# A change to a kernel

A Trainium2 kernel in Tile. Each change is traced through the code before it is run; then its result is given, and at the end why.

## The inputs

From the reference program:

~~~python
D_MODEL = 1024
BATCH = 1
SEQ = 1024
DEPTH = 2
N_AB_LAYERS = (DEPTH + 1) // 2
N_C_LAYERS = DEPTH // 2
RG_WIDTH = D_MODEL
RG_BLOCKS = 8
RG_BLOCK_DIM = RG_WIDTH // RG_BLOCKS
RG_CONV = 4
RG_C = 8.0
HG_WIDTH = D_MODEL
HG_HEAD_DIM = 128
HG_HEADS = HG_WIDTH // HG_HEAD_DIM
HG_CHUNK = 64
AB_IN_WIDTH = 2 * RG_WIDTH + 4 * HG_WIDTH
AB_MIX_WIDTH = RG_WIDTH + HG_WIDTH
AB_SPLITS = [RG_WIDTH, 2 * RG_WIDTH, 2 * RG_WIDTH + HG_WIDTH,
             2 * RG_WIDTH + 2 * HG_WIDTH, 2 * RG_WIDTH + 3 * HG_WIDTH]
RW_WIDTH = 2 * D_MODEL
RW_HEAD_DIM = 64
RW_HEADS = RW_WIDTH // RW_HEAD_DIM
RW_LORA = 64
RMS_EPS = 1e-6
GN_EPS = 64e-5
kernel_name = "hybrid_rglru_hgrn2_rwkv7_trunk"
_first_inputs = setup_inputs
_narrow_inputs = setup_inputs
~~~

The reference program's inputs, by name, type and shape:

~~~text
x: float32 [1, 1024, 1024]
ab_norm_g: float32 [1, 1024]
ab_w_in: float32 [1, 1024, 6144]
rg_conv_w: float32 [1, 4, 1024]
rg_conv_b: float32 [1, 1024]
rg_w_a: float32 [1, 8, 128, 128]
rg_b_a: float32 [1, 1024]
rg_w_x: float32 [1, 8, 128, 128]
rg_b_x: float32 [1, 1024]
rg_lambda: float32 [1, 1024]
hg_lb_logits: float32 [2, 1024]
hg_norm_g: float32 [1, 128]
ab_w_out: float32 [1, 2048, 1024]
c_norm_g: float32 [1, 1024]
c_mu: float32 [1, 6, 1024]
c_w_r: float32 [1, 1024, 2048]
c_w_k: float32 [1, 1024, 2048]
c_w_v: float32 [1, 1024, 2048]
c_w_g: float32 [1, 1024, 2048]
c_w0: float32 [1, 2048]
c_w1: float32 [1, 1024, 64]
c_w2: float32 [1, 64, 2048]
c_a0: float32 [1, 2048]
c_a1: float32 [1, 1024, 64]
c_a2: float32 [1, 64, 2048]
c_k_k: float32 [1, 2048]
c_k_a: float32 [1, 2048]
c_r_k: float32 [1, 32, 64]
c_lnx_g: float32 [1, 2048]
c_lnx_b: float32 [1, 2048]
c_w_o: float32 [1, 2048, 1024]
final_g: float32 [1024]
~~~

## The kernel

This version passes the check below. Parts that the changes do not touch are left out, as marked.

~~~python
import math
from contextlib import ExitStack
import concourse.bass as bass
import concourse.tile as tile
from concourse import mybir
from concourse.masks import make_identity
from concourse._compat import with_exitstack
F32 = mybir.dt.float32
F32R = mybir.dt.float32r
U32 = mybir.dt.uint32
AF = mybir.ActivationFunctionType
ALU = mybir.AluOpType
AX = mybir.AxisListType
PSUM = bass.MemoryType.PSUM
DRAM = bass.MemoryType.DRAM
P = 128
T = 1024
D = 1024
TH = 512
NK = D // P
NCH = TH // 64
NPAIR = 16
KAPPA = math.exp(-0.5)
@with_exitstack
def trunk_kernel(ctx: ExitStack, tc: tile.TileContext, I, out, dbg=None):
    nc = tc.nc
    V, S, G, PE = nc.vector, nc.scalar, nc.gpsimd, nc.tensor
    mult, add, sub = ALU.mult, ALU.add, ALU.subtract
    cp = ctx.enter_context(tc.tile_pool(name="cp", bufs=1))
    wp = ctx.enter_context(tc.tile_pool(name="wp", bufs=3))
    bigs = ExitStack()
    big = [bigs.enter_context(tc.tile_pool(name="big", bufs=16))]
    pp = [bigs.enter_context(tc.tile_pool(name="pp", bufs=1, space=PSUM))]
    nb_ = [dict(g=3, m=2, q=2, e=1)]
    dp = ctx.enter_context(tc.tile_pool(name="dp", bufs=1, space=DRAM))
    def bank(tag):
        return lambda name: pp[0].tile([P, 512], F32, tag=tag, bufs=nb_[0][tag], name=name)
    pg, pm, pe_, pq_, pb_, ps_, ph_, py_ = (bank(t) for t in "gmeqbshy")
    def after(later, earlier):
        tc.add_manual_dep(later.ins, earlier.ins.name,
                          mybir.DependencyInfo(mybir.DependencyClass.NoSync, mybir.DependencyReason.DATA),
                          reason="order of activation tables")
    setup = ExitStack()
    tp = setup.enter_context(tc.tile_pool(name="tp", bufs=1))
    ident = cp.tile([P, P], F32, name="ident")
    make_identity(nc, ident)
    onesr = cp.tile([P, P], F32R, name="onesr")
    bd = cp.tile([P, P], F32, name="bd")
    triu = cp.tile([P, P], F32, name="triu")
    rwm = cp.tile([P, P], F32, name="rwm")
    cols = cp.tile([P, 4], F32, name="cols")
# ... lines 52 to 55 left out
    sm64 = cp.tile([P, TH], F32, name="sm64")
# ... lines 57 to 60 left out
    strict = tp.tile([P, P], F32, name="strict")
    G.affine_select(out=strict, in_=triu, compare_op=ALU.is_ge, fill=0.0, base=-1,
                    pattern=[[1, P]], channel_multiplier=-1)
    G.affine_select(out=triu, in_=triu, compare_op=ALU.is_ge, fill=0.0, base=0,
                    pattern=[[1, P]], channel_multiplier=-1)
# ... lines 66 to 68 left out
    tmpc = tp.tile([P, P], F32, name="tmpc")
# ... lines 70 to 73 left out
    cent = cp.tile([P, P], F32, name="cent")
    V.scalar_tensor_tensor(cent, tmpc, -1.0 / 64, ident, op0=mult, op1=add)
    blk = tp.tile([P, P], F32, name="blk")
    G.memset(blk, 1.0)
    bd16 = cp.tile([P, P], F32, name="bd16")
    bd3 = blk.rearrange("p (b t) -> p b t", t=16)
    G.affine_select(out=bd16.rearrange("p (b t) -> p b t", t=16), in_=bd3, compare_op=ALU.is_ge, fill=0.0,
                    base=0, pattern=[[-16, 8], [0, 16]], channel_multiplier=1)
    G.affine_select(out=bd16.rearrange("p (b t) -> p b t", t=16), in_=bd16.rearrange("p (b t) -> p b t", t=16),
                    compare_op=ALU.is_ge, fill=0.0, base=15, pattern=[[16, 8], [0, 16]], channel_multiplier=-1)
    bmz2 = cp.tile([P, P], F32, name="bmz2")
# ... lines 85 to 94 left out
    for gi, grp in enumerate(groups):
        n = sum(r for _, r in grp)
        rows = tp.tile([P, P], F32, name=f"rows{gi}")
# ... lines 98 to 111 left out
        pt = cp.tile([P, P], F32, name=f"prm{gi}")
# ... lines 113 to 119 left out
    small = cp.tile([P, 12, 8], F32, name="small")
    e_, y_, y2, hh, sp8, spn8, q0, q1, lb, omlb, q2, q3 = (small[:, i, :] for i in range(12))
    S.activation(e_, lam, AF.Abs)
    S.activation(e_, e_, AF.Exp, scale=-1.0)
    V.tensor_scalar(y_, e_, 2.0, None, op0=add)
    V.reciprocal(y_, y_)
    V.tensor_tensor(y_, y_, e_, op=mult)
    V.tensor_tensor(y2, y_, y_, op=mult)
    V.tensor_scalar(hh, y2, 1.0 / 17, 1.0 / 15, op0=mult, op1=add)
    for c in (13, 11, 9, 7, 5, 3, 1):
        V.tensor_tensor(hh, hh, y2, op=mult)
        V.tensor_scalar(hh, hh, 1.0 / c, None, op0=add)
    V.tensor_tensor(hh, hh, y_, op=mult)
    V.tensor_scalar(q0, lam, -1.0, 0.0, op0=mult, op1=ALU.max)
    V.scalar_tensor_tensor(q0, hh, 2.0, q0, op0=mult, op1=add)
    V.tensor_scalar(sp8, q0, 8.0, None, op0=mult)
# ... lines 136 to 142 left out
    V.tensor_tensor(q3, q3, q2, op=add)
    V.reciprocal(q3, q3)
    V.tensor_tensor(lb, q2, q3, op=mult)
    V.tensor_scalar(omlb, lb, -1.0, 1.0, op0=mult, op1=add)
    eye = cp.tile([64, 16, 16], F32, name="eye")
# ... lines 148 to 150 left out
    bm64 = cp.tile([P, 64], F32, name="bm64")
    V.tensor_tensor(bm64, bd16[:, 0:64], bd16[:, 64:128], op=add)
    bmz = cp.tile([P, 32], F32, name="bmz")
# ... lines 154 to 156 left out
    kam1 = cp.tile([P, 16], F32, name="kam1")
    V.tensor_scalar(kam1, prm["c_k_a"], -1.0, 1.0, op0=mult, op1=add)
    y0d = dp.tile([16, P, T], F32, name="y0d")
    h1d = dp.tile([T, D], F32, name="h1d")
    u1d = dp.tile([2, P, NK, TH], F32, name="u1d")
    rd = dp.tile([2, NPAIR, P, TH], F32, name="rd")
    gd = dp.tile([2, NPAIR, P, TH], F32, name="gd")
    vd = dp.tile([2, NPAIR, P, TH], F32, name="vd")
    y1d = dp.tile([16, P, T], F32, name="y1d")
    cd = dp.tile([2, NPAIR, P, TH], F32, name="cd")
    ad = dp.tile([2, NPAIR, P, TH], F32, name="ad")
    def load_w(src, k, c, name):
        k2 = k // 2
        v = src.rearrange("(k p) c -> p k c", p=P)
        hs, ls = [], []
        for q in range(2):
            ks = slice(q * k2, (q + 1) * k2)
            st = wp.tile([P, k2, c], F32, tag="wst", bufs=2, name=f"wst_{name}")
            nc.sync.dma_start(st, v[:, ks])
            h, l = wsplit(st, k2, c, name)
            hs += [h[:, i] for i in range(k2)]
            ls += [l[:, i] for i in range(k2)]
        return hs, ls
    def wsplit(st, k2, c, name):
        h = wp.tile([P, k2, c], F32R, tag="wH", bufs=3, name=f"wH_{name}")
        l = wp.tile([P, k2, c], F32R, tag="wL", bufs=3, name=f"wL_{name}")
        S.copy(h, st)
        V.tensor_tensor(l, st, h.bitcast(F32), op=sub)
        return h, l
    def xtiles(name):
        return ([big[0].tile([P, TH], F32R, tag="xH", name=f"{name}H{k}") for k in range(NK)],
                [big[0].tile([P, TH], F32R, tag="xL", name=f"{name}L{k}") for k in range(NK)])
    def gemm(ps, w, xh, xl):
        h, l = w
        for k in range(NK):
            PE.matmul(ps, h[k], xh[k], start=(k == 0), stop=False)
            PE.matmul(ps, h[k], xl[k], start=False, stop=False)
            PE.matmul(ps, l[k], xh[k], start=False, stop=(k == NK - 1))
    def rms_rstd(pool, ss, n, width, name):
        v = pool.tile([P, n], F32, tag="rs_v", bufs=2, name=f"rsv_{name}")
        r = pool.tile([P, n], F32, tag="rs_r", bufs=2, name=f"rsr_{name}")
        t = pool.tile([P, n], F32, tag="rs_t", bufs=2, name=f"rst_{name}")
        V.tensor_scalar(v, ss, 1.0 / width, 1e-6, op0=mult, op1=add)
        S.activation(r, v, AF.Sqrt)
        V.reciprocal(r, r)
        V.tensor_tensor(t, r, r, op=mult)
        V.tensor_tensor(t, t, v, op=mult)
        V.tensor_scalar(t, t, -0.5, 1.5, op0=mult, op1=add)
        V.tensor_tensor(r, r, t, op=mult)
        return r
    def split(pool, x, shape, tag, name, bufs=2):
        h = pool.tile(shape, F32R, tag=tag + "h", bufs=bufs, name=f"{name}_h")
        l = pool.tile(shape, F32R, tag=tag + "l", bufs=bufs, name=f"{name}_l")
        S.copy(h, x)
        G.tensor_tensor(l, x, h.bitcast(F32), op=sub)
        return h, l
    def out_proj(hf, yd, W, finish):
# ... lines 214 to 218 left out
        for q in range(16):
            st = wp.tile([P, TH], F32, tag="wst", bufs=2, name="yst")
# ... lines 221 to 240 left out
    with tc.tile_pool(name="pre", bufs=1) as pre:
        for hf in range(2):
            ss = pre.tile([P, 4], F32, tag="ss", bufs=2, name=f"ss{hf}")
            xts = []
            for tb in range(4):
                xt = pre.tile([P, D], F32, tag="xt", bufs=6, name=f"xt{tb}")
                r0 = hf * TH + tb * P
                (nc.sync if tb % 2 else nc.scalar).dma_start(xt, x2[r0:r0 + P, :])
                jk = pre.tile([P, D], F32, tag="jk", bufs=2, name="jk")
# ... lines 250 to 266 left out
    w0 = l0.enter_context(tc.tile_pool(name="w0", bufs=1))
    def W0(tag, name=None, bufs=1, shape=(P, TH), dtype=F32):
        return w0.tile(list(shape), dtype, tag=tag, bufs=bufs, name=name or tag)
# ... lines 270 to 276 left out
    hg_state = {}
    def wblock(c0, name):
        return load_w(Win[:, c0:c0 + P], NK, P, name)
    def rg_block(n):
        wxa = wblock(n * P, "xa")
        wa = W0("wa", bufs=2, shape=(P, P))
# ... lines 283 to 305 left out
        for hf in range(2):
# ... lines 307 to 334 left out
            nc.sync.dma_start(y0d[n, :, hf * TH:(hf + 1) * TH], y)
    def hg_block(n):
        lbc, omc = lb[:, n:n + 1], omlb[:, n:n + 1]
        wf = wblock(3072 + n * P, "f")
# ... lines 339 to 384 left out
        for hf in range(2):
# ... lines 386 to 397 left out
            V.copy_predicated(sc.rearrange("p (b t) -> p b t", t=P),
                              triu.bitcast(U32).unsqueeze(1).broadcast_to([P, 4, P]),
                              psc.rearrange("p (b t) -> p b t", t=P))
            pkv = pq_("pkv")
            for b in range(4):
                bs = slice(b * P, (b + 1) * P)
                PE.matmul(pkv[:, bs], kt[:, bs], vt[:, bs], start=True, stop=True)
            po = pe_("po")
            for b in range(4):
                bs = slice(b * P, (b + 1) * P)
                first = hf == 0 and b == 0
                sm = None
# ... lines 410 to 413 left out
                if not first:
                    PE.matmul(po[:, bs], sm, qd[:, bs], start=False, stop=True)
                nst = W0("st", bufs=3, shape=(P, P))
                if first:
# ... lines 418 to 430 left out
            pvr = pm("pvr")
            PE.matmul(pvr, onesr, sqh, start=True, stop=False)
            PE.matmul(pvr, onesr, sql, start=False, stop=True)
            S.activation(sq, pvr, AF.Ln, scale=1.0 / P, bias=eps6)
            S.activation(sq, sq, AF.Exp, scale=-0.5)
            V.tensor_tensor(sq, po, sq, op=mult)
            y = W0("y", bufs=2)
            G.tensor_tensor(y, sq, sg, op=mult)
            nc.sync.dma_start(y0d[8 + n, :, hf * TH:(hf + 1) * TH], y)
    for n in range(8):
        rg_block(n)
        hg_block(n)
    l0.close()
    with tc.tile_pool(name="e0", bufs=1) as e0:
        for hf in range(2):
            ht = e0.tile([P, 4, D], F32, tag="ht", bufs=1, name=f"ht{hf}")
            for tb in range(4):
                r0 = hf * TH + tb * P
                nc.scalar.dma_start(ht[:, tb, :], x2[r0:r0 + P, :])
            def fin0(tb, cs, acc):
                V.tensor_tensor(ht[:, tb, cs], acc, ht[:, tb, cs], op=add)
            out_proj(hf, y0d, I["ab_w_out"][0], fin0)
            ss = e0.tile([P, 4], F32, tag="ss", bufs=2, name=f"ss1{hf}")
            for tb in range(4):
                r0 = hf * TH + tb * P
                nc.sync.dma_start(h1d[r0:r0 + P, :], ht[:, tb, :])
                jk = e0.tile([P, D], F32, tag="jk", bufs=2, name="jk")
                S.activation(jk, ht[:, tb, :], AF.Square, accum_out=ss[:, tb:tb + 1])
            rstd = rms_rstd(e0, ss, 4, D, f"h{hf}")
            hs = []
            for tb in range(4):
                hh_ = e0.tile([P, D], F32, tag="hs", bufs=4, name=f"hs{tb}")
                V.tensor_scalar(hh_, ht[:, tb, :], rstd[:, tb:tb + 1], None, op0=mult)
                hs.append(hh_)
            for k in range(NK):
                ps = pm("hT")
                for tb in range(4):
                    PE.transpose(ps[:, tb * P:(tb + 1) * P], hs[tb][:, k * P:(k + 1) * P], ident)
                uk = e0.tile([P, TH], F32, tag="uk", bufs=3, name="uk")
                S.activation(uk, ps, AF.Copy, scale=prm["c_norm_g"][:, k:k + 1])
                nc.sync.dma_start(u1d[hf, :, k, :], uk)
    if dbg is not None and "h1" in dbg:
        nc.sync.dma_start(dbg["h1"], h1d)
        return
    hr = (slice(0, 64), slice(64, 128))
    ur = (slice(64, 128), slice(0, 64))
    sper = cp.tile([P, NPAIR, 64], F32, name="sper")
    lor = []
    def shifted(pool, hf, k, tu="u", td="dl"):
        u = pool.tile([P, TH + 1], F32, tag=tu, bufs=2 if tu == "u" else 1, name="u")
        nc.sync.dma_start(u[:, 1:], u1d[hf, :, k, :])
        if hf == 0:
            G.memset(u[:, 0:1], 0.0)
        else:
            nc.sync.dma_start(u[:, 0:1], u1d[0, :, k, TH - 1:TH])
        dl = pool.tile([P, TH], F32, tag=td, bufs=1, name="dl")
        G.tensor_tensor(dl, u[:, 0:TH], u[:, 1:TH + 1], op=sub)
        return u[:, 1:TH + 1], dl
    def mix(x, u, dl, i, k, xh, xl):
        V.scalar_tensor_tensor(x, dl, prm["c_mu"][:, i * 8 + k:i * 8 + k + 1], u, op0=mult, op1=add)
        S.copy(xh, x)
        G.tensor_tensor(xl, x, xh.bitcast(F32), op=sub)
    with tc.tile_pool(name="gr", bufs=1) as gr:
        ws = []
        for w1 in ("c_w1", "c_a1"):
            hs, ls = [], []
            v = I[w1][0].rearrange("(k p) c -> p k c", p=P)
            for q in range(2):
                st = wp.tile([P, 4, P], F32, tag="wst", bufs=2, name="l1st")
                for d in range(2):
                    nc.sync.dma_start(st[:, :, d * 64:(d + 1) * 64], v[:, q * 4:q * 4 + 4])
                h = gr.tile([P, 4, P], F32R, name=f"{w1}h{q}")
                l = gr.tile([P, 4, P], F32R, name=f"{w1}l{q}")
                S.copy(h, st)
                V.tensor_tensor(l, st, h.bitcast(F32), op=sub)
                hs += [h[:, i] for i in range(4)]
                ls += [l[:, i] for i in range(4)]
            ws.append((hs, ls))
        for hf in range(2):
            pss = [pm("lora"), pm("lora")]
            for k in range(NK):
                u, dl = shifted(gr, hf, k)
                for j, i in ((0, 1), (1, 4)):
                    xh = gr.tile([P, TH], F32R, tag="lxh", bufs=2, name="lxh")
                    xl = gr.tile([P, TH], F32R, tag="lxl", bufs=2, name="lxl")
                    mix(gr.tile([P, TH], F32, tag="xm", bufs=2, name="xm"), u, dl, i, k, xh, xl)
                    h, l = ws[j]
                    PE.matmul(pss[j], h[k], xh, start=(k == 0), stop=False)
                    PE.matmul(pss[j], h[k], xl, start=False, stop=False)
                    PE.matmul(pss[j], l[k], xh, start=False, stop=(k == NK - 1))
            fl = gr.tile([P, TH], F32R, name=f"lorl{hf}")
            fs = []
            for j, act in ((0, AF.Tanh), (1, AF.Copy)):
                f = gr.tile([P, TH], F32, tag="lf", bufs=2, name="lf")
                S.activation(f, pss[j], act)
                fh = gr.tile([P, TH], F32R, name=f"lorh{hf}{j}")
                S.copy(fh, f)
                V.tensor_tensor(fl[hr[j]], f[hr[j]], fh[hr[j]].bitcast(F32), op=sub)
                fs.append(fh)
            lor.append((fs, fl))
        for j, W in ((0, I["c_w2"][0]), (1, I["c_a2"][0])):
            for q in range(4):
                st = wp.tile([P, 512], F32, tag="wst", bufs=2, name="l2st")
                for d in range(2):
                    nc.sync.dma_start(st[d * 64:(d + 1) * 64, :], W[:, q * 512:(q + 1) * 512])
                hl = wp.tile([P, 512], F32R, tag="wH", bufs=3, name="l2hl")
                S.copy(hl, st)
                h2 = wp.tile([P, 512], F32R, tag="wL", bufs=3, name="l2h")
                V.tensor_copy(h2[0:64], hl[0:64].bitcast(F32))
                V.tensor_tensor(h2[64:128], st[64:128], hl[64:128].bitcast(F32), op=sub)
                for pq in range(4):
                    p = q * 4 + pq
                    cs = slice(pq * P, (pq + 1) * P)
                    for hf in range(2):
                        ps = pg("lora2")
                        PE.matmul(ps, h2[:, cs], lor[hf][0][j], start=True, stop=False)
                        PE.matmul(ps, hl[hr[j], cs], lor[hf][1][hr[j]], start=False, stop=True)
                        o = gr.tile([P, TH], F32, tag="gro", bufs=3, name="gro")
                        S.activation(o, ps, AF.Sigmoid, bias=prm["c_w0" if j == 0 else "c_a0"][:, p:p + 1])
                        if j == 0:
                            o2 = gr.tile([P, TH], F32, tag="cum", bufs=2, name="cum")
# ... lines 552 to 555 left out
        for i, nm, W in ((5, "g", I["c_w_g"][0]), (0, "r", I["c_w_r"][0]), (3, "v", I["c_w_v"][0])):
            xs = []
            for hf in range(2):
                xh, xl = xtiles(nm)
                for k in range(NK):
                    u, dl = shifted(gr, hf, k)
                    x = gr.tile([P, TH], F32, tag="xm", bufs=2, name="xm")
                    mix(x, u, dl, i, k, xh[k], xl[k])
                xs.append((xh, xl))
            for p in range(NPAIR):
                w = load_w(W[:, p * P:(p + 1) * P], NK, P, nm)
                for hf in range(2):
                    ps = pg("gr")
                    gemm(ps, w, *xs[hf])
                    o = gr.tile([P, TH], F32, tag="gro", bufs=3, name="gro")
# ... lines 571 to 574 left out
                    else:
                        S.copy(o, ps)
                        nc.scalar.dma_start((rd if nm == "r" else vd)[hf, p], o)
    identr = cp.tile([P, P], F32R, name="identr")
    V.tensor_copy(identr, ident)
    id2r = cp.tile([P, 64], F32R, name="id2r")
    for h in range(2):
        V.tensor_copy(id2r[hr[h]], ident[hr[h], hr[h]])
    bigs.close()
    u1 = ctx.enter_context(ExitStack())
    big[0] = u1.enter_context(tc.tile_pool(name="big1", bufs=8))
    pp[0] = u1.enter_context(tc.tile_pool(name="pp1", bufs=1, space=PSUM))
    nb_[0] = dict(g=1, e=1, m=2, b=1, s=1, h=1, y=1)
    w1p = u1.enter_context(tc.tile_pool(name="w1", bufs=1))
    def W1(tag, bufs=1, shape=(P, TH), dtype=F32, name=None):
        return w1p.tile(list(shape), dtype, tag=tag, bufs=bufs, name=name or tag)
    def ch(t, w=64):
        return t.rearrange("p (c t) -> p c t", t=w)
    xkv = {}
    def stage_x(hf):
        xk = xtiles("xk")
        for k in range(NK):
            u, dl = shifted(w1p, hf, k, "lam", "sqa")
            mix(W1("ysq", name="xm"), u, dl, 2, k, xk[0][k], xk[1][k])
        xkv[hf] = xk
    tabs = S.preload_act_table_set("natural_log_exp_and_others")
    after(tabs, lact)
    def stage_g(u):
        hf, p = u["hf"], u["p"]
        cs = slice(p * P, (p + 1) * P)
        wk = load_w(I["c_w_k"][0][:, cs], NK, P, "k")
        pk = pg("pk")
        gemm(pk, wk, *xkv[hf])
        u["kr"] = W1("kr", bufs=3)
        S.copy(u["kr"], pk)
    def halves(tag, bufs, shape):
        return [W1(tag, bufs=bufs, shape=shape) for _ in range(2)]
    def stage_a(u):
        hf, p = u["hf"], u["p"]
        pv1 = slice(p, p + 1)
        kr = u["kr"]
        vb = W1("vb")
        nc.scalar.dma_start(vb, vd[hf, p])
        rt = W1("r")
        nc.scalar.dma_start(rt, rd[hf, p])
        cum = W1("cum")
        nc.scalar.dma_start(cum, cd[hf, p])
        a = W1("a")
        nc.scalar.dma_start(a, ad[hf, p])
        lamt = W1("lam", shape=(P, NCH, 65))
        G.memset(lamt[:, :, 0:1], 1.0)
        after(S.activation(lamt[:, :, 1:65], ch(cum), AF.Exp, scale=-KAPPA), tabs)
        lc = W1("lc", bufs=4, shape=(P, NCH))
        G.tensor_scalar(lc, lamt[:, :, 64], 1.0, None, op0=mult)
        li = cum
        S.activation(li, cum, AF.Exp, scale=KAPPA)
        k = W1("k", bufs=2)
        S.activation(k, a, AF.Identity, scale=prm["c_k_a"][:, pv1], bias=kam1[:, pv1])
        V.tensor_tensor(k, kr, k, op=mult)
        sq = W1("sqa")
        S.activation(sq, kr, AF.Square, scale=prm["c_k_k"][:, pv1])
        pn = pe_("pn")
        PE.matmul(pn, bd, sq, start=True, stop=True)
        V.tensor_scalar(sq, pn, 1e-24, None, op0=ALU.max)
        S.activation(sq, sq, AF.Ln)
        S.activation(sq, sq, AF.Exp, scale=-0.5)
        kk = kr
        V.scalar_tensor_tensor(kk, kr, prm["c_k_k"][:, pv1], sq, op0=mult, op1=mult)
        pt = W1("P", bufs=3, shape=(P, NCH, P))
        bk = W1("BK", bufs=2, shape=(P, NCH, P))
        V.scalar_tensor_tensor(pt[:, :, 0:64], ch(kk), -1.0, lamt[:, :, 0:64], op0=mult, op1=mult)
        V.tensor_tensor(pt[:, :, 64:128], ch(rt), lamt[:, :, 1:65], op=mult)
        G.tensor_tensor(kk, kk, a, op=mult)
        for h in range(2):
            G.tensor_tensor(bk[hr[h], :, h * 64:h * 64 + 64], ch(k)[hr[h]], ch(li)[hr[h]], op=mult)
            V.tensor_tensor(bk[hr[h], :, 64 - h * 64:128 - h * 64], ch(kk)[hr[h]], ch(li)[hr[h]], op=mult)
        V.scalar_tensor_tensor(rt, rt, prm["c_r_k"][:, pv1], k, op0=mult, op1=mult)
        pb = pe_("pb")
        PE.matmul(pb, bd, rt, start=True, stop=True)
        bv = W1("bv", bufs=4)
        V.tensor_tensor(bv, pb, vb, op=mult)
        am = halves("am", 6, (P, 2, 4, P))
        nd = dp.tile([NCH * 2 * 4160], F32, tag="nd", bufs=2, name="nd")
        ndw = nd.rearrange("(c h x) -> c h x", h=2, x=4160)
        for q in range(2):
            for h in range(2):
                pa = pm("pa")
                for c in range(4):
                    PE.matmul(pa[:, c * P:(c + 1) * P], bk[hr[h], q * 4 + c, :], pt[hr[h], q * 4 + c, :],
                              start=True, stop=True)
                V.tensor_tensor(am[q][:, h], pa.rearrange("p (c t) -> p c t", t=P),
                                rwm.unsqueeze(1).broadcast_to([P, 4, P]), op=mult)
                nc.sync.dma_start(
                    ndw[q * 4:q * 4 + 4, 1 - h, 0:4096].rearrange("c (m t) -> m c t", t=64), am[q][ur[h], h, :, 0:64])
        nb = W1("nb", shape=(64, 16, 16))
        nc.sync.dma_start(nb, nd.rearrange("(p x) -> p x", x=1040)[:, 0:1024].rearrange(
            "p (m s) -> p m s", s=64)[:, :, 0:16])
        pat = pm("pat")
        for c in range(NCH):
            for h in range(2):
                PE.matmul(pat[ur[h], c * 64:(c + 1) * 64], pt[hr[h], c, 0:64], ident[hr[h], hr[h]],
                          start=True, stop=True, tile_position=(hr[h].start, ur[h].start))
        atm = W1("atm", bufs=3, shape=(P, NCH, 64))
        S.copy(atm.rearrange("p c k -> p (c k)"), pat)
        bkt = W1("bkt", bufs=3, shape=(P, 2, NCH, 64))
        for h in range(2):
            pbt = pm("pbt")
            for c in range(NCH):
                PE.transpose(pbt[:, c * 64:(c + 1) * 64], bk[hr[h], c, :], ident[hr[h], hr[h]])
            S.copy(bkt[:, h].rearrange("p c d -> p (c d)"), pbt)
        u.update(pt=pt, am=am, bkt=bkt, atm=atm, bv=bv, nb=nb, lc=lc)
    def stage_b(u):
        am, nb = u["am"], u["nb"]
        vT = W1("vT")
        nc.scalar.dma_start(vT, vd[u["hf"], u["p"]])
        uv = halves("uv", 4, (P, 2, 4, 64))
        pvt = pb_("pvt")
        for c in range(NCH):
            for h in range(2):
                PE.matmul(pvt[hr[h], c * 64:(c + 1) * 64], vT[hr[h], c * 64:(c + 1) * 64], cent[hr[h], hr[h]],
                          start=True, stop=True, tile_position=(h * 64, h * 64))
        for q in range(2):
            for h in range(2):
                S.copy(uv[q][hr[h], h], pvt[hr[h], q * 256:(q + 1) * 256].rearrange("p (c v) -> p c v", v=64))
        pr0 = pb_("pr0")
        for c in range(NCH):
            for h in range(2):
                PE.matmul(pr0[ur[h], c * 64:(c + 1) * 64], am[c // 4][hr[h], h, c % 4, 0:64],
                          uv[c // 4][hr[h], h, c % 4, :], start=True, stop=True,
                          tile_position=(hr[h].start, ur[h].start))
        rs = W1("rs", bufs=2, shape=(P, NCH, 64))
        S.copy(rs.rearrange("p c v -> p (c v)"), pr0)
        xd = dp.tile([NCH, P, 16], F32, tag="xd", bufs=2, name="xd")
        xi = W1("xi", bufs=2, shape=(64, 16, 16))
        G.tensor_scalar(xi, eye, 1.0, None, op0=mult)
        tmp = W1("itmp", shape=(64, 64))
        for m in range(0, 15):
            w = 15 - m
            n = m + 1
            t3 = tmp[:, 0:n * w].rearrange("p (i t) -> p i t", t=w)
            V.tensor_tensor(t3, xi[:, 0:n, m:m + 1].broadcast_to([64, n, w]),
                            nb[:, m:m + 1, m + 1:16].broadcast_to([64, n, w]), op=mult)
            V.tensor_tensor(xi[:, 0:n, m + 1:16], xi[:, 0:n, m + 1:16], t3, op=add)
        nc.sync.dma_start(xd.rearrange("c (k i) t -> (c k) i t", i=16), xi)
        yq = W1("yq", shape=(P, NCH, 2, 16))
        for d in range(2):
            nc.sync.dma_start(yq[:, :, d], xd.rearrange("c r t -> r c t"))
        xt = W1("xt", bufs=2, shape=(P, NCH, 64))
        G.tensor_tensor(xt.rearrange("p c (a x) -> p c a x", a=2),
                        yq.rearrange("p c d t -> p c (d t)").unsqueeze(2).broadcast_to([P, NCH, 2, 32]),
                        bm64.rearrange("p (a x) -> p a x", a=2).unsqueeze(1).broadcast_to([P, NCH, 2, 32]), op=mult)
        yt = W1("yt", shape=(P, NCH, 32))
        V.transpose(yt.rearrange("p c t -> p (c t)"), yq.rearrange("p c d t -> p (c d t)"))
        quads = [(h, b, slice(ur[h].start + b * 32, ur[h].start + b * 32 + 32)) for h in range(2) for b in range(2)]
        px = pb_("px")
        for c in range(NCH):
            for h, b, rq in quads:
                r16 = slice(rq.start, rq.start + 16)
                PE.matmul(px[rq, c * 32:c * 32 + 32], am[c // 4][r16, h, c % 4, b * 32:b * 32 + 32], yt[r16, c, :],
                          start=True, stop=True, tile_position=(rq.start, rq.start))
        x1 = W1("x1", shape=(P, NCH, 32))
        V.tensor_tensor(x1, px[:, 0:256].rearrange("p (c t) -> p c t", t=32),
                        bmz.unsqueeze(1).broadcast_to([P, NCH, 32]), op=mult)
        px2 = pb_("px2")
        for c in range(NCH):
            for h, b, rq in quads:
                PE.matmul(px2[rq, c * 64:c * 64 + 64], x1[rq, c, :], xt[rq, c, :], start=True, stop=True,
                          tile_position=(rq.start, rq.start))
        V.tensor_tensor(xt.rearrange("p c t -> p (c t)"), px2, xt.rearrange("p c t -> p (c t)"), op=add)
        x1 = W1("x1", shape=(P, NCH, 32))
        for h in range(2):
            r0 = ur[h].start
            V.transpose(x1[r0:r0 + 32].rearrange("p c t -> p (c t)"), xt[r0:r0 + 32, :, 0:32])
        pl = pb_("pl")
        for c in range(NCH):
            for h in range(2):
                r0 = ur[h].start
                ra, rb = slice(r0, r0 + 32), slice(r0 + 32, r0 + 64)
                PE.matmul(pl[rb, c * 32:c * 32 + 32], am[c // 4][ra, h, c % 4, 32:64], x1[ra, c, :],
                          start=True, stop=True, tile_position=(r0, r0 + 32))
        for h in range(2):
            rb = slice(ur[h].start + 32, ur[h].start + 64)
            S.copy(x1[rb].rearrange("p c t -> p (c t)"), pl[rb, 0:256])
        pl2 = pb_("pl2")
        for c in range(NCH):
            for h in range(2):
                r0 = ur[h].start
                ra, rb = slice(r0, r0 + 32), slice(r0 + 32, r0 + 64)
                PE.matmul(pl2[ra, c * 32:c * 32 + 32], x1[rb, c, :], xt[rb, c, 32:64], start=True, stop=True,
                          tile_position=(r0 + 32, r0))
        for h in range(2):
            ra = slice(ur[h].start, ur[h].start + 32)
            S.copy(xt[ra, :, 32:64], pl2[ra, 0:256].rearrange("p (c t) -> p c t", t=32))
        u.update(xt=xt, uv=uv, rs=rs)
    def stage_s(u):
        hf, p = u["hf"], u["p"]
        xt, lc, pt, am, bkt, atm, uv, rs = (u[n_] for n_ in ("xt", "lc", "pt", "am", "bkt", "atm", "uv", "rs"))
        def cs(c):
            return slice(c * 64, c * 64 + 64)
        p1 = ps_("p1")
        for c in range(NCH):
            for h in range(2):
                PE.matmul(p1[ur[h], cs(c)], xt[ur[h], c, :], atm[ur[h], c, :], start=True, stop=True,
                          tile_position=(ur[h].start, ur[h].start))
        t1 = W1("t1", shape=(P, NCH, 64))
        S.copy(t1.rearrange("p c k -> p (c k)"), p1)
        p0 = ps_("p0")
        for c in range(NCH):
            for h in range(2):
                PE.matmul(p0[ur[h], cs(c)], xt[ur[h], c, :], rs[ur[h], c, :], start=True, stop=True,
                          tile_position=(ur[h].start, ur[h].start))
        for q in range(2):
            V.tensor_copy(uv[q][ur[0], 0], p0[ur[0], q * 256:(q + 1) * 256].rearrange("p (c v) -> p c v", v=64))
            S.copy(uv[q][ur[1], 1], p0[ur[1], q * 256:(q + 1) * 256].rearrange("p (c v) -> p c v", v=64))
        p2 = ps_("p2")
        mi = PE.matmul(p2, identr, id2r.unsqueeze(1).broadcast_to([P, NCH, 64]), start=True, stop=False,
                       skip_group_check=True)
        for c in range(NCH):
            for h in range(2):
                m_ = PE.matmul(p2[hr[h], cs(c)], t1[ur[h], c, :], bkt[ur[h], h, c, :], start=False, stop=True,
                               tile_position=(ur[h].start, hr[h].start), skip_group_check=True)
                after(m_, mi)
        gm = W1("gm", shape=(P, NCH, 64))
        S.copy(gm.rearrange("p c k -> p (c k)"), p2)
        p3 = ps_("p3")
        for c in range(NCH):
            for h in range(2):
                PE.matmul(p3[hr[h], cs(c)], t1[ur[h], c, :], am[c // 4][ur[h], h, c % 4, 64:128], start=True,
                          stop=True, tile_position=(ur[h].start, hr[h].start))
        rp = W1("rp", shape=(P, NCH, 64))
        V.tensor_tensor(rp, p3.rearrange("p (c t) -> p c t", t=64), pt[:, :, 64:128], op=add)
        ph = ph_("ph")
        f = [None, None]
        for c in range(NCH):
            for h in range(2):
                m_ = PE.matmul(ph[hr[h], cs(c)], bkt[:, h, c, :], uv[c // 4][:, h, c % 4, :], start=(c == 0),
                               stop=False, skip_group_check=True)
                if c == 0:
                    f[h] = m_
                else:
                    after(m_, f[h])
        sts = W1("sts", bufs=2, shape=(P, NCH, 64))
        st = None if hf == 0 else sper[:, p, :]
        sl = []
        for c in range(NCH):
# ... lines 820 to 823 left out
            if st is not None:
                for h in range(2):
                    PE.matmul(ph[hr[h], cs(c)], gm[hr[h], c, :], st[hr[h], :], start=False, stop=True,
                              tile_position=(hr[h].start, hr[h].start), skip_group_check=True)
            nst = sper[:, p, :] if last else sts[:, c, :]
            V.tensor_scalar(nst, ph[:, cs(c)], lc[:, c:c + 1], None, op0=mult)
            st = nst
        py = py_("py")
        f = [None, None]
        for c in range(NCH):
            for h in range(2):
                m_ = PE.matmul(py[hr[h], cs(c)], uv[c // 4][:, h, c % 4, :], am[c // 4][:, h, c % 4, 64:128],
                               start=(c == 0), stop=False, skip_group_check=True)
                if c == 0:
                    f[h] = m_
                else:
                    after(m_, f[h])
        for c in range(NCH):
            if sl[c] is not None:
                for h in range(2):
                    PE.matmul(py[hr[h], cs(c)], sl[c][hr[h], :], rp[hr[h], c, :], start=False, stop=True,
                              tile_position=(hr[h].start, hr[h].start), skip_group_check=True)
        ysb = W1("ysb", bufs=2)
        S.copy(ysb, py)
        u["py"] = ysb
    def stage_n(u):
        hf, p = u["hf"], u["p"]
        pv1 = slice(p, p + 1)
        ysb = u["py"]
        gt = W1("gt")
        nc.scalar.dma_start(gt, gd[hf, p])
# ... lines 855 to 857 left out
        PE.matmul(pvr, bd, ysq, start=True, stop=True)
        S.activation(ysq, pvr, AF.Ln, scale=1.0 / 64, bias=epsgn)
        S.activation(ysq, ysq, AF.Exp, scale=-0.5)
        V.tensor_tensor(ysq, ysb, ysq, op=mult)
        V.scalar_tensor_tensor(ysq, ysq, prm["c_lnx_g"][:, pv1], u["bv"], op0=mult, op1=add)
        V.scalar_tensor_tensor(gt, ysq, prm["c_lnx_b"][:, pv1], gt, op0=add, op1=mult)
        nc.sync.dma_start(y1d[p, :, hf * TH:(hf + 1) * TH], gt)
    units = [dict(hf=hf, p=p) for hf in range(2) for p in range(NPAIR)]
    n = len(units)
# ... lines 867 to 880 left out
    big[0] = ctx.enter_context(tc.tile_pool(name="big2", bufs=16))
    pp[0] = ctx.enter_context(tc.tile_pool(name="pp2", bufs=1, space=PSUM))
    nb_[0] = dict(g=4)
    with tc.tile_pool(name="fp", bufs=1) as fp:
        fgb = fp.tile([P, D], F32, name="fgb")
        nc.sync.dma_start(fgb, I["final_g"].rearrange("(o d) -> o d", o=1).broadcast_to([P, D]))
        for hf in range(2):
            ht = fp.tile([P, 4, D], F32, tag="hf", bufs=2, name="hf")
            nc.scalar.dma_start(ht, h1d[hf * TH:(hf + 1) * TH, :].rearrange("(b p) d -> p b d", p=P))
            def fin1(tb, c_, acc):
                V.tensor_tensor(ht[:, tb, c_], acc, ht[:, tb, c_], op=add)
            out_proj(hf, y1d, I["c_w_o"][0], fin1)
            ss = fp.tile([P, 4], F32, tag="ssf", bufs=2, name="ssf")
            for tb in range(4):
                jk = fp.tile([P, D], F32, tag="jk", bufs=2, name="jkf")
                S.activation(jk, ht[:, tb, :], AF.Square, accum_out=ss[:, tb:tb + 1])
            rstd = rms_rstd(fp, ss, 4, D, f"f{hf}")
            for tb in range(4):
                V.scalar_tensor_tensor(ht[:, tb, :], ht[:, tb, :], rstd[:, tb:tb + 1], fgb, op0=mult, op1=mult)
                r0 = hf * TH + tb * P
                nc.sync.dma_start(out[0, r0:r0 + P, :], ht[:, tb, :])
_INS = ["x", "ab_norm_g", "ab_w_in", "rg_conv_w", "rg_conv_b", "rg_w_a", "rg_b_a", "rg_w_x", "rg_b_x",
        "rg_lambda", "hg_lb_logits", "hg_norm_g", "ab_w_out", "c_norm_g", "c_mu", "c_w_r", "c_w_k", "c_w_v",
        "c_w_g", "c_w0", "c_w1", "c_w2", "c_a0", "c_a1", "c_a2", "c_k_k", "c_k_a", "c_r_k", "c_lnx_g",
        "c_lnx_b", "c_w_o", "final_g"]
_OUTS = [((1, 1024, 1024), "float32")]
def kernel(**inputs):
# ... lines 908 to 911 left out
    from concourse.bass_utils import run_bass_kernel_spmd as _run
    nc = _bacc.Bacc("TRN2", target_bir_lowering=False, num_devices=1)
    arrays, args = {}, {}
    for name in _INS:
        a = _np.ascontiguousarray(inputs[name])
        arrays[f"in_{name}_dram"] = a
        args[name] = nc.dram_tensor(f"in_{name}_dram", a.shape, _mybir.dt.from_np(a.dtype), kind="ExternalInput").ap()
    shape, dtype = _OUTS[0]
    o = nc.dram_tensor("out_0_dram", shape, _mybir.dt.from_np(_np.dtype(dtype)), kind="ExternalOutput").ap()
    with _tile.TileContext(nc, schedule_with_timeline_sim=True) as tc:
        trunk_kernel(tc, args, o)
    r = _run(nc, [arrays], core_ids=[0])
    return r.results[0]["out_0_dram"]
~~~

## The check

Each version is built for the chip and then run in the instruction-level simulator with its race detector on. The run must end, and the outputs must be finite and agree with the reference within bounds. A version can fail by a data race, a semaphore race, a deadlock, NaN or inf, wrong values, a read of memory that it has not written, or a refusal by the build. The simulator fills memory that was never written with NaN and refuses most reads of bytes that still belong to an earlier tile. Tile gives a tile its slot at its first write; tiles of one tag take their slots in the order in which the code first writes them, while other ready work may be reordered; a deadlock over slots is found when the kernel is built.

## Change 1, to the kernel above

~~~diff
--- before.py
+++ after.py
@@ -590,6 +590,8 @@
         return w1p.tile(list(shape), dtype, tag=tag, bufs=bufs, name=name or tag)
     def ch(t, w=64):
         return t.rearrange("p (c t) -> p c t", t=w)
+    def eo(t):
+        return t.rearrange("p (g e t) -> p g e t", e=2, t=64)
     xkv = {}
     def stage_x(hf):
         xk = xtiles("xk")
@@ -640,14 +642,16 @@
         S.activation(sq, sq, AF.Exp, scale=-0.5)
         kk = kr
         V.scalar_tensor_tensor(kk, kr, prm["c_k_k"][:, pv1], sq, op0=mult, op1=mult)
-        pt = W1("P", bufs=3, shape=(P, NCH, P))
+        pt = W1("P", bufs=3, shape=(P, 16, 64))
         bk = W1("BK", bufs=2, shape=(P, NCH, P))
-        V.scalar_tensor_tensor(pt[:, :, 0:64], ch(kk), -1.0, lamt[:, :, 0:64], op0=mult, op1=mult)
-        V.tensor_tensor(pt[:, :, 64:128], ch(rt), lamt[:, :, 1:65], op=mult)
+        lam2 = lamt.rearrange("p (g e) t -> p g e t", e=2)
+        for e in range(2):
+            V.scalar_tensor_tensor(pt[:, 1 - e:8:2], eo(kk)[:, :, e], -1.0, lam2[:, :, e, 0:64], op0=mult, op1=mult)
+        V.tensor_tensor(pt[:, 8:16], ch(rt), lamt[:, :, 1:65], op=mult)
         G.tensor_tensor(kk, kk, a, op=mult)
-        for h in range(2):
-            G.tensor_tensor(bk[hr[h], :, h * 64:h * 64 + 64], ch(k)[hr[h]], ch(li)[hr[h]], op=mult)
-            V.tensor_tensor(bk[hr[h], :, 64 - h * 64:128 - h * 64], ch(kk)[hr[h]], ch(li)[hr[h]], op=mult)
+        bk4 = bk.rearrange("p (g e) (j t) -> p g (e j) t", e=2, j=2)
+        G.tensor_tensor(bk4[:, :, 0:4:3], eo(k), eo(li), op=mult)
+        V.tensor_tensor(bk4[:, :, 1:3], eo(kk), eo(li), op=mult)
         V.scalar_tensor_tensor(rt, rt, prm["c_r_k"][:, pv1], k, op0=mult, op1=mult)
         pb = pe_("pb")
         PE.matmul(pb, bd, rt, start=True, stop=True)
@@ -655,54 +659,55 @@
         V.tensor_tensor(bv, pb, vb, op=mult)
         am = halves("am", 6, (P, 2, 4, P))
         nd = dp.tile([NCH * 2 * 4160], F32, tag="nd", bufs=2, name="nd")
-        ndw = nd.rearrange("(c h x) -> c h x", h=2, x=4160)
+        ndw = nd.rearrange("(g h e x) -> g h e x", h=2, e=2, x=4160)
         for q in range(2):
             for h in range(2):
                 pa = pm("pa")
                 for c in range(4):
-                    PE.matmul(pa[:, c * P:(c + 1) * P], bk[hr[h], q * 4 + c, :], pt[hr[h], q * 4 + c, :],
-                              start=True, stop=True)
+                    i = q * 4 + c
+                    PE.matmul(pa[:, c * P:(c + 1) * P], bk[hr[h], i, :],
+                              pt[hr[h], i ^ 1:i + 9:8 + i - (i ^ 1)], start=True, stop=True)
                 V.tensor_tensor(am[q][:, h], pa.rearrange("p (c t) -> p c t", t=P),
                                 rwm.unsqueeze(1).broadcast_to([P, 4, P]), op=mult)
-                nc.sync.dma_start(
-                    ndw[q * 4:q * 4 + 4, 1 - h, 0:4096].rearrange("c (m t) -> m c t", t=64), am[q][ur[h], h, :, 0:64])
+                for e in range(2):
+                    nc.sync.dma_start(
+                        ndw[q * 2:q * 2 + 2, h, 1 - e, 0:4096].rearrange("g (m t) -> m g t", t=64),
+                        am[q][ur[e], h, e::2, 0:64])
         nb = W1("nb", shape=(64, 16, 16))
         nc.sync.dma_start(nb, nd.rearrange("(p x) -> p x", x=1040)[:, 0:1024].rearrange(
             "p (m s) -> p m s", s=64)[:, :, 0:16])
         pat = pm("pat")
-        for c in range(NCH):
-            for h in range(2):
-                PE.matmul(pat[ur[h], c * 64:(c + 1) * 64], pt[hr[h], c, 0:64], ident[hr[h], hr[h]],
-                          start=True, stop=True, tile_position=(hr[h].start, ur[h].start))
-        atm = W1("atm", bufs=3, shape=(P, NCH, 64))
+        for g in range(4):
+            PE.transpose(pat[:, g * P:(g + 1) * P], pt[:, 2 * g:2 * g + 2].rearrange("p c t -> p (c t)"), ident)
+        atm = W1("atm", bufs=3, shape=(P, 8, 64))
         S.copy(atm.rearrange("p c k -> p (c k)"), pat)
-        bkt = W1("bkt", bufs=3, shape=(P, 2, NCH, 64))
-        for h in range(2):
+        bkt = W1("bkt", bufs=3, shape=(P, 2, 8, 64))
+        for e in range(2):
             pbt = pm("pbt")
-            for c in range(NCH):
-                PE.transpose(pbt[:, c * 64:(c + 1) * 64], bk[hr[h], c, :], ident[hr[h], hr[h]])
-            S.copy(bkt[:, h].rearrange("p c d -> p (c d)"), pbt)
+            for g in range(4):
+                PE.transpose(pbt[:, g * P:(g + 1) * P], bk[:, 2 * g + e, :], ident)
+            S.copy(bkt[:, e].rearrange("p c d -> p (c d)"), pbt)
         u.update(pt=pt, am=am, bkt=bkt, atm=atm, bv=bv, nb=nb, lc=lc)
+    def cs(c):
+        return slice(c * 64, c * 64 + 64)
     def stage_b(u):
         am, nb = u["am"], u["nb"]
         vT = W1("vT")
         nc.scalar.dma_start(vT, vd[u["hf"], u["p"]])
         uv = halves("uv", 4, (P, 2, 4, 64))
         pvt = pb_("pvt")
-        for c in range(NCH):
-            for h in range(2):
-                PE.matmul(pvt[hr[h], c * 64:(c + 1) * 64], vT[hr[h], c * 64:(c + 1) * 64], cent[hr[h], hr[h]],
-                          start=True, stop=True, tile_position=(h * 64, h * 64))
+        for g in range(4):
+            PE.matmul(pvt[:, g * P:(g + 1) * P], vT[:, g * P:(g + 1) * P], cent, start=True, stop=True)
         for q in range(2):
-            for h in range(2):
-                S.copy(uv[q][hr[h], h], pvt[hr[h], q * 256:(q + 1) * 256].rearrange("p (c v) -> p c v", v=64))
+            for e in range(2):
+                S.copy(uv[q][hr[e], e], pvt[hr[e], q * 256:(q + 1) * 256].rearrange("p (c v) -> p c v", v=64))
         pr0 = pb_("pr0")
-        for c in range(NCH):
-            for h in range(2):
-                PE.matmul(pr0[ur[h], c * 64:(c + 1) * 64], am[c // 4][hr[h], h, c % 4, 0:64],
-                          uv[c // 4][hr[h], h, c % 4, :], start=True, stop=True,
-                          tile_position=(hr[h].start, ur[h].start))
-        rs = W1("rs", bufs=2, shape=(P, NCH, 64))
+        for j in range(8):
+            for e in range(2):
+                c = (j // 2) * 2 + e
+                PE.matmul(pr0[ur[e], cs(j)], am[c // 4][hr[e], j % 2, c % 4, 0:64], uv[j // 4][hr[e], e, j % 4, :],
+                          start=True, stop=True, tile_position=(hr[e].start, ur[e].start))
+        rs = W1("rs", bufs=2, shape=(P, 8, 64))
         S.copy(rs.rearrange("p c v -> p (c v)"), pr0)
         xd = dp.tile([NCH, P, 16], F32, tag="xd", bufs=2, name="xd")
         xi = W1("xi", bufs=2, shape=(64, 16, 16))
@@ -725,19 +730,20 @@
                         bm64.rearrange("p (a x) -> p a x", a=2).unsqueeze(1).broadcast_to([P, NCH, 2, 32]), op=mult)
         yt = W1("yt", shape=(P, NCH, 32))
         V.transpose(yt.rearrange("p c t -> p (c t)"), yq.rearrange("p c d t -> p (c d t)"))
-        quads = [(h, b, slice(ur[h].start + b * 32, ur[h].start + b * 32 + 32)) for h in range(2) for b in range(2)]
+        quads = [(e, b, slice(ur[e].start + b * 32, ur[e].start + b * 32 + 32)) for e in range(2) for b in range(2)]
         px = pb_("px")
         for c in range(NCH):
-            for h, b, rq in quads:
+            for e, b, rq in quads:
                 r16 = slice(rq.start, rq.start + 16)
-                PE.matmul(px[rq, c * 32:c * 32 + 32], am[c // 4][r16, h, c % 4, b * 32:b * 32 + 32], yt[r16, c, :],
+                ce = (c // 2) * 2 + e
+                PE.matmul(px[rq, c * 32:c * 32 + 32], am[ce // 4][r16, c % 2, ce % 4, b * 32:b * 32 + 32], yt[r16, c, :],
                           start=True, stop=True, tile_position=(rq.start, rq.start))
         x1 = W1("x1", shape=(P, NCH, 32))
         V.tensor_tensor(x1, px[:, 0:256].rearrange("p (c t) -> p c t", t=32),
                         bmz.unsqueeze(1).broadcast_to([P, NCH, 32]), op=mult)
         px2 = pb_("px2")
         for c in range(NCH):
-            for h, b, rq in quads:
+            for e, b, rq in quads:
                 PE.matmul(px2[rq, c * 64:c * 64 + 64], x1[rq, c, :], xt[rq, c, :], start=True, stop=True,
                           tile_position=(rq.start, rq.start))
         V.tensor_tensor(xt.rearrange("p c t -> p (c t)"), px2, xt.rearrange("p c t -> p (c t)"), op=add)
@@ -750,7 +756,8 @@
             for h in range(2):
                 r0 = ur[h].start
                 ra, rb = slice(r0, r0 + 32), slice(r0 + 32, r0 + 64)
-                PE.matmul(pl[rb, c * 32:c * 32 + 32], am[c // 4][ra, h, c % 4, 32:64], x1[ra, c, :],
+                ce = (c // 2) * 2 + h
+                PE.matmul(pl[rb, c * 32:c * 32 + 32], am[ce // 4][ra, c % 2, ce % 4, 32:64], x1[ra, c, :],
                           start=True, stop=True, tile_position=(r0, r0 + 32))
         for h in range(2):
             rb = slice(ur[h].start + 32, ur[h].start + 64)
@@ -769,45 +776,47 @@
     def stage_s(u):
         hf, p = u["hf"], u["p"]
         xt, lc, pt, am, bkt, atm, uv, rs = (u[n_] for n_ in ("xt", "lc", "pt", "am", "bkt", "atm", "uv", "rs"))
-        def cs(c):
-            return slice(c * 64, c * 64 + 64)
         p1 = ps_("p1")
-        for c in range(NCH):
-            for h in range(2):
-                PE.matmul(p1[ur[h], cs(c)], xt[ur[h], c, :], atm[ur[h], c, :], start=True, stop=True,
-                          tile_position=(ur[h].start, ur[h].start))
-        t1 = W1("t1", shape=(P, NCH, 64))
+        for j in range(8):
+            for e in range(2):
+                PE.matmul(p1[ur[e], cs(j)], xt[ur[e], j, :], atm[ur[e], j, :], start=True, stop=True,
+                          tile_position=(ur[e].start, ur[e].start))
+        t1 = W1("t1", shape=(P, 8, 64))
         S.copy(t1.rearrange("p c k -> p (c k)"), p1)
         p0 = ps_("p0")
-        for c in range(NCH):
-            for h in range(2):
-                PE.matmul(p0[ur[h], cs(c)], xt[ur[h], c, :], rs[ur[h], c, :], start=True, stop=True,
-                          tile_position=(ur[h].start, ur[h].start))
+        for j in range(8):
+            for e in range(2):
+                PE.matmul(p0[ur[e], cs(j)], xt[ur[e], j, :], rs[ur[e], j, :], start=True, stop=True,
+                          tile_position=(ur[e].start, ur[e].start))
         for q in range(2):
             V.tensor_copy(uv[q][ur[0], 0], p0[ur[0], q * 256:(q + 1) * 256].rearrange("p (c v) -> p c v", v=64))
             S.copy(uv[q][ur[1], 1], p0[ur[1], q * 256:(q + 1) * 256].rearrange("p (c v) -> p c v", v=64))
-        p2 = ps_("p2")
-        mi = PE.matmul(p2, identr, id2r.unsqueeze(1).broadcast_to([P, NCH, 64]), start=True, stop=False,
-                       skip_group_check=True)
-        for c in range(NCH):
-            for h in range(2):
-                m_ = PE.matmul(p2[hr[h], cs(c)], t1[ur[h], c, :], bkt[ur[h], h, c, :], start=False, stop=True,
-                               tile_position=(ur[h].start, hr[h].start), skip_group_check=True)
-                after(m_, mi)
         gm = W1("gm", shape=(P, NCH, 64))
-        S.copy(gm.rearrange("p c k -> p (c k)"), p2)
-        p3 = ps_("p3")
-        for c in range(NCH):
-            for h in range(2):
-                PE.matmul(p3[hr[h], cs(c)], t1[ur[h], c, :], am[c // 4][ur[h], h, c % 4, 64:128], start=True,
-                          stop=True, tile_position=(ur[h].start, hr[h].start))
         rp = W1("rp", shape=(P, NCH, 64))
-        V.tensor_tensor(rp, p3.rearrange("p (c t) -> p c t", t=64), pt[:, :, 64:128], op=add)
+        for e in range(2):
+            p2 = ps_("p2")
+            mi = PE.matmul(p2[:, 0:256], identr, id2r.unsqueeze(1).broadcast_to([P, 4, 64]), start=True, stop=False,
+                           skip_group_check=True)
+            for g in range(4):
+                for h in range(2):
+                    j = 2 * g + h
+                    m_ = PE.matmul(p2[hr[h], cs(g)], t1[ur[e], j, :], bkt[ur[e], e, j, :], start=False, stop=True,
+                                   tile_position=(ur[e].start, hr[h].start), skip_group_check=True)
+                    after(m_, mi)
+            S.copy(gm[:, e::2], p2[:, 0:256].rearrange("p (c k) -> p c k", k=64))
+            for g in range(4):
+                for h in range(2):
+                    m_ = PE.matmul(p2[hr[h], cs(4 + g)], t1[ur[e], 2 * g + h, :],
+                                   am[g // 2][ur[e], h, 2 * (g % 2) + e, 64:128], start=False, stop=True,
+                                   tile_position=(ur[e].start, hr[h].start), skip_group_check=True)
+                    after(m_, mi)
+            V.tensor_tensor(rp[:, e::2], p2[:, 256:512].rearrange("p (c t) -> p c t", t=64), pt[:, 8 + e::2], op=add)
         ph = ph_("ph")
         f = [None, None]
         for c in range(NCH):
             for h in range(2):
-                m_ = PE.matmul(ph[hr[h], cs(c)], bkt[:, h, c, :], uv[c // 4][:, h, c % 4, :], start=(c == 0),
+                j = (c // 2) * 2 + h
+                m_ = PE.matmul(ph[hr[h], cs(c)], bkt[:, c % 2, j, :], uv[c // 4][:, c % 2, j % 4, :], start=(c == 0),
                                stop=False, skip_group_check=True)
                 if c == 0:
                     f[h] = m_
@@ -832,7 +841,8 @@
         f = [None, None]
         for c in range(NCH):
             for h in range(2):
-                m_ = PE.matmul(py[hr[h], cs(c)], uv[c // 4][:, h, c % 4, :], am[c // 4][:, h, c % 4, 64:128],
+                j = (c // 2) * 2 + h
+                m_ = PE.matmul(py[hr[h], cs(c)], uv[c // 4][:, c % 2, j % 4, :], am[c // 4][:, h, c % 4, 64:128],
                                start=(c == 0), stop=False, skip_group_check=True)
                 if c == 0:
                     f[h] = m_
~~~

### Trace

1. Hunks in order.
- `eo`: views 512 columns as (g=4, e=2, t=64); chunk c = 2g+e.
- stage_a: `pt` becomes (P,16,64), slots 0..7 for kk, 8..15 for r; `bk` is written over all partitions through `bk4`.
- `ndw` becomes (g h e x); `pa` moving operand is a strided slice; two DMAs per (q,h).
- `pat`, `pbt`: 128×128 transposes, tag m; `bkt` indexed by e.
- stage_b: `pvt` is 4 full matmuls with `cent`; `uv`, `pr0` reindexed, tag b.
- `px`, `pl`: `am` indexed by `ce`.
- stage_s: `p1`, `p0` renamed loops; `p2`, `p3` merged, one tile of tag s per e.
- `ph`, `py`: operands reindexed.
All SBUF tile sizes are unchanged (pt 1024 floats per partition both ways).

2. Layout. Before, the partition half holding kk rows was ur[h], column block c. After, it is ur[e], column block j = 2g+h. Each tensor is tested against this.

3. `pt`: `pt[:, 1 - e:8:2]`: e=0 writes slots 1,3,5,7 from chunks 0,2,4,6; e=1 writes 0,2,4,6 from 1,3,5,7. Chunk c sits in slot c^1; slots 8..15 get r. All 16 are written. Read `i ^ 1:i + 9:8 + i - (i ^ 1)`: i=0 gives 1:9:7 = {1,8}; i=1 gives 0:10:9 = {0,9}; i=6 gives 7:15:7 = {7,14}; i=7 gives 6:16:9 = {6,15}. Each is [kk chunk i | r chunk i], 128 moving elements, stop 16 within bounds. Partition step stays in dim 0.

4. `bk4` index e*2+j: `0:4:3` = (e0,j0),(e1,j1) get k; `1:3` = (e0,j1),(e1,j0) get kk. Even chunks are [k|kk], odd [kk|k]; so k rows land in hr[e], kk rows in ur[e] of `pa`. All four blocks written; inputs are SBUF from partition 0, legal for GpSimd. Does mask `rwm` still fit? Its definition is left out. The old code applied one `rwm` to both row orders (h=0 [k|kk], h=1 [kk|k]) with the same column order, so its two row halves serve either order, and the new orders are those same two.

5. `nd`: source `am[q][ur[e], h, e::2, 0:64]` holds chunks q*4+e, q*4+e+2, so g = 2q, 2q+1, matching `q * 2:q * 2 + 2`. Block index g*4+h*2+(1-e) covers 0..15 once. `nb` reads 1040-float rows, four per block; row r reads r*1040 + m*64 + 0..15, at most 3120+960+15 = 4095, inside the written 4096. `xd` folds `(c k)` with k=8: c = 2g+h = j, k = (1-e)*4+kb, rows (1-e)*64.. = ur[e]. So `xt[ur[e], j]` belongs to chunk 2g+e, head h, as step 2 requires.

6. `pat`: input columns are slot 2g (chunk 2g+1) then slot 2g+1 (chunk 2g). Output rows 0:64 are e=1 = ur[1], rows 64:128 e=0 = ur[0]; columns are 128 channels, h-major, giving j. `pbt` for e: rows k in hr[e], kk in ur[e], columns (g,h,d), so `bkt[:, e, j]`. Four transposes fill 512 columns; nothing accumulates.

7. `pvt`: the old product contracted channels of head h: out[t,v] = Σ vT[ch,t]·cent[ch,v]. The new one contracts 128 channels, which needs `cent` block-diagonal. `cent = tmpc*(-1/64) + ident`; the lines writing `tmpc` (70 to 73) are left out, so this point stays open. With block-diagonal `cent`, rows are (e,t) = hr[e], columns (g,h,v), and `uv[q][hr[e], e]` takes j = 4q..4q+3. The ur[e] halves are written in stage_s by the two unchanged copies from `p0`, before `ph` reads all partitions.

8. `pr0`: j=0,e=0: c=0, `am[0][hr0,0,0]`, `uv[0][hr0,0,0]`; j=5,e=1: c=5, head 1, `am[1][hr1,1,1]`, `uv[1][hr1,1,1]`; j=7,e=0: c=6, `am[1][hr0,1,2]`, `uv[1][hr0,0,3]`. Consistent. The two row tiles write one bank in different quadrants (ur[e] disjoint), the same geometry per matmul as before. `px` and `pl`: c=5 acts as j, head `c % 2` = 1, ce = 4+e, rows in ur[e]. Correct; `p1`, `p0` match `atm`, `rs`.

9. Row tiles in `p2`. The Trainium skill, PSUM — Partial Sum Buffer, states that different row tiles of one tiling mode writing one bank × quadrant collide. All 64-row matmuls of one `p2` tile use row tile `ur[e].start`; h changes only the column tile. A merged e would have collided; the `for e` loop with a fresh `ps_("p2")` separates them. With s=1, the e=1 tile takes the slot once the `gm` copy and `rp` add of e=0 finish, and those depend on nothing later, so no slot cycle forms. `mi` is a full-array matmul followed by 64-row tiles, ordered by `after(m_, mi)`.

10. Written-bits in `p2`. `mi` has `start=True`, M=128, columns 0:256. By the same page it clears the bits over the whole bank on all four quadrants and sets them on 0:256 only. Matmuls into `cs(g)`, g=0..3, add onto the identity. Matmuls into `cs(4 + g)`, columns 256..511, have `start=False`, find clear bits and overwrite. Each (h, g) region is written once: 2 halves × 4 blocks cover 128 × 256. Stale `p0` bytes there are replaced, not added to or read. For e=1 the new `mi` clears again. `after(m_, mi)` keeps them behind the clear, and matmuls complete in program order on TensorE.

11. Engines sharing the `p2` bank: `S.copy` reads 0:256, PE then writes 256:512, VectorE reads 256:512. These are accesses by different engines to one bank of one Tile tile, and Tile serialises such pairs with semaphores. `gm[:, e::2]` gets chunks e, e+2, e+4, e+6; `pt[:, 8 + e::2]` gives r slots of the same chunks, 4 each. `am[g // 2][ur[e], h, 2 * (g % 2) + e]`: g=3,e=1 is q=1, index 3, chunk 7. One PSUM input on the add: legal.

12. `ph`: c=5,h=0: j=4, `bkt[:,1,4]`, `uv[1][:,1,0]`; j//4 = c//4 for every c. c=7,h=1: j=7, `uv[1][:,1,3]`. `py` pairs `uv` rows (v in hr[e], u in ur[e]) with `am[..][:, h, c % 4]` rows (k in hr[e], kk in ur[e]). They agree. Lines 820 to 823 and 867 to 880 are left out. The module-level `cs` is shadowed only locally in stage_g.

13. Weighing. Every reindexing traced agrees with one layout, every new read has a prior writer, and space is unchanged. The riskiest new access is the `start=False` write into `p2[hr[h], cs(4 + g)]`, closed by `mi` with `start=True` over 128 partitions and `after(m_, mi)`. The open point is the off-diagonal content of `cent`, which would give wrong values if nonzero, and the printed lines show no such fault. The forecast is a pass.

Verdict before the run: it passes the check (chance of passing: 66 in 100).

### Result

The version passed the check.

## Why change 1 passed

A near version failed with a data race:

~~~text
PsumBankConflict: PSUM bank conflict (core 0): PE WRITE(p2_13192) and the earlier PE WRITE(p2_13192) both use PSUM bank 5, partitions 64-95, and nothing orders them: the earlier instruction is PE instruction #7345 and engine PE is only synchronized with PE instructions through #7325. PSUM collision: two Tensor Engine matmuls from different row tiles (stationary operands at SBUF partitions 0 and 64, tiling mode 64x64) write the same PSUM bank quadrant (partitions 64-127 and 64-127) without ordering. The PE array runs different row tiles of one tiling mode concurrently; on trn2 this is NRT error 1004 (PSUM_COLLISION) at 4 or more fp32 columns per matmul and silently wrong sums at 1-2 columns.
[cut]
~~~

From that version to this one:

~~~diff
--- before.py
+++ after.py
@@ -792,24 +792,24 @@
             V.tensor_copy(uv[q][ur[0], 0], p0[ur[0], q * 256:(q + 1) * 256].rearrange("p (c v) -> p c v", v=64))
             S.copy(uv[q][ur[1], 1], p0[ur[1], q * 256:(q + 1) * 256].rearrange("p (c v) -> p c v", v=64))
-        p2 = ps_("p2")
-        mi = PE.matmul(p2, identr, id2r.unsqueeze(1).broadcast_to([P, NCH, 64]), start=True, stop=False,
-                       skip_group_check=True)
-        for j in range(8):
-            for e in range(2):
-                c, h = (j // 2) * 2 + e, (j + e) % 2
-                jj = (j // 2) * 2 + h
-                m_ = PE.matmul(p2[hr[h], cs(c)], t1[ur[e], jj, :], bkt[ur[e], e, jj, :], start=False, stop=True,
-                               tile_position=(ur[e].start, hr[h].start), skip_group_check=True)
-                after(m_, mi)
         gm = W1("gm", shape=(P, NCH, 64))
-        S.copy(gm.rearrange("p c k -> p (c k)"), p2)
-        p3 = ps_("p3")
-        for j in range(8):
-            for e in range(2):
-                c, h = (j // 2) * 2 + e, (j + e) % 2
-                PE.matmul(p3[hr[h], cs(c)], t1[ur[e], (j // 2) * 2 + h, :], am[c // 4][ur[e], h, c % 4, 64:128], start=True,
-                          stop=True, tile_position=(ur[e].start, hr[h].start))
         rp = W1("rp", shape=(P, NCH, 64))
-        V.tensor_tensor(rp, p3.rearrange("p (c t) -> p c t", t=64), pt[:, 8:16], op=add)
+        for e in range(2):
+            p2 = ps_("p2")
+            mi = PE.matmul(p2[:, 0:256], identr, id2r.unsqueeze(1).broadcast_to([P, 4, 64]), start=True, stop=False,
+                           skip_group_check=True)
+            for g in range(4):
+                for h in range(2):
+                    j = 2 * g + h
+                    m_ = PE.matmul(p2[hr[h], cs(g)], t1[ur[e], j, :], bkt[ur[e], e, j, :], start=False, stop=True,
+                                   tile_position=(ur[e].start, hr[h].start), skip_group_check=True)
+                    after(m_, mi)
+            S.copy(gm[:, e::2], p2[:, 0:256].rearrange("p (c k) -> p c k", k=64))
+            for g in range(4):
+                for h in range(2):
+                    m_ = PE.matmul(p2[hr[h], cs(4 + g)], t1[ur[e], 2 * g + h, :],
+                                   am[g // 2][ur[e], h, 2 * (g % 2) + e, 64:128], start=False, stop=True,
+                                   tile_position=(ur[e].start, hr[h].start), skip_group_check=True)
+                    after(m_, mi)
+            V.tensor_tensor(rp[:, e::2], p2[:, 256:512].rearrange("p (c t) -> p c t", t=64), pt[:, 8 + e::2], op=add)
         ph = ph_("ph")
         f = [None, None]
~~~

The change moves the kk rows to `ur[e]` while the outputs of `p2` stay in `hr[h]`. Once e and h are independent, one output quadrant can be written from either row tile. The near version did this in one tile: `c, h = (j // 2) * 2 + e, (j + e) % 2`. At j=0, e=1 the stationary operand starts at partition 0 and writes `hr[1]`, columns 64:128. At j=1, e=0 it starts at partition 64 and writes `hr[1]`, columns 0:64. This matches the message (partitions 0 and 64, quadrants 64-127), and is likely its pair. `after(m_, mi)` orders each matmul only behind `mi`.

The rule comes from the message and from the Trainium skill, PSUM — Partial Sum Buffer, which agree: different row tiles of one tiling mode must not write one bank × quadrant unordered. In the original kernel `tile_position=(ur[h].start, hr[h].start)` tied each quadrant to one row tile.

Now `p2 = ps_("p2")` stands inside `for e in range(2):`, so every 64-row matmul of a tile uses `ur[e].start`. With `s=1`, the e=1 tile waits for the `gm` and `rp` reads of e=0. The near `p3` loop had the same pattern (not run past the first fault). The pass is the simulator's; a chip was not run.

The trace in hindsight. The forecast was right. Step 9 decided it: all 64-row matmuls of one `p2` tile share `ur[e].start`, and "A merged e would have collided" is what the near run shows. One remark in step 12 is false, though harmless: `cs` is not module-level but a name of `trunk_kernel`, where the loop over `c_w2` and `c_a2` also binds it as `cs = slice(pq * P, (pq + 1) * P)`; `def cs(c)` rebinds it before `stage_b` and `stage_s` are called. Step 10's overwrite into `cs(4 + g)` is confirmed in the simulator. Steps 4 and 7 rested on left-out lines (`rwm`, `tmpc`); the pass settles that `rwm` fits both row orders and that the 128-channel product with `cent` gives the right values. Step 13 ranked the `start=False` write as riskiest, whereas the near run points to the row-tile split of step 9.

To carry over. When a change alters which SBUF partition half feeds tiled matmuls, list the row tile starts that write each quadrant of each PSUM tile. Two different starts of one tiling mode on one bank × quadrant need separate banks, or a real wait or an explicit drain between them.
